# A change to a kernel

A Trainium2 kernel in raw Bass. Each change is traced through the code before it is run; then its result is given, and at the end why.

## The inputs

From the reference program:

~~~python
D_MODEL = 1024
BATCH = 1
SEQ = 1024
DEPTH = 1
CHUNK = 64
N_META = 16
Q_BLOCK = 128
C_CONV = D_MODEL // 2
CONV_K = 31
N_HEADS = D_MODEL // 128
QK_NOPE = 64
QK_ROPE = 32
V_DIM = 64
Q_LORA = 3 * D_MODEL // 8
KV_LORA = D_MODEL // 4
ROPE_THETA = 10000.0
D_ATTN = N_HEADS * V_DIM
D_MIX = C_CONV + D_ATTN
N_IN = 2 * C_CONV + Q_LORA + KV_LORA + QK_ROPE
N_GROUPS = 4
EXPERTS_PER_GROUP = 8
N_EXPERTS = N_GROUPS * EXPERTS_PER_GROUP
TOP_K = 2
D_EXPERT = D_MODEL // 4
MOE_BLOCK = 128
DEEPNORM_ALPHA = (2.0 * DEPTH) ** 0.25
DEEPNORM_BETA = (8.0 * DEPTH) ** -0.25
EPS = 1e-5
NEG_INF = -1e30
kernel_name = 'hybrid_conv_mla_hmoe_deepnorm'
~~~

The reference program's inputs, by name, type and shape:

~~~text
x: float32 [1, 1024, 1024]
meta_tokens: float32 [16, 1024]
ln_in_g: float32 [1024]
ln_in_b: float32 [1024]
w_in: float32 [1, 1024, 1696]
conv_w: float32 [1, 31, 512]
conv_b: float32 [1, 512]
conv_ln_g: float32 [1, 512]
conv_ln_b: float32 [1, 512]
q_norm_g: float32 [1, 384]
w_uq: float32 [1, 384, 768]
kv_norm_g: float32 [1, 256]
w_ukv: float32 [1, 256, 1024]
conv_out_g: float32 [1, 512]
attn_out_g: float32 [1, 512]
w_o: float32 [1, 1024, 1024]
ln1_g: float32 [1, 1024]
ln1_b: float32 [1, 1024]
w_rg: float32 [1, 1024, 4]
b_rg: float32 [1, 4]
w_re: float32 [1, 1024, 32]
b_re: float32 [1, 32]
w_gate: float32 [1, 32, 1024, 256]
w_up: float32 [1, 32, 1024, 256]
w_down: float32 [1, 32, 256, 1024]
ln2_g: float32 [1, 1024]
ln2_b: float32 [1, 1024]
~~~

## The kernel

This version passes the check below. Parts that the changes do not touch are left out, as marked.

~~~python
import concourse.bass as bass
from concourse import mybir
from contextlib import ExitStack
import numpy as np
F32 = mybir.dt.float32
I32 = mybir.dt.int32
ALU = mybir.AluOpType
ACT = mybir.ActivationFunctionType
AX = mybir.AxisListType
P = 128
D = 1024
T = 1024
NT = T // P
META = 16
KD = D // P
C = 512
NC4 = C // P
TAPS = 31
CHUNK = 64
H = 8
NOPE, ROPE, VD = 64, 32, 64
QK = NOPE + ROPE
QL, KVL = 384, 256
ZR = QL + KVL + ROPE
G, EG, E = 4, 8, 32
F = 256
MAXB = E + 2 * T // P - 1
ALPHA = float(np.float32(2.0 ** 0.25))
EPS = 1e-5
PAD = TAPS - 1 - META
UW = PAD + META + T
# ... lines 32 to 34 left out
K_ID = 0
K_TRI = K_ID + P
K_ONE = K_TRI + P
K_COS = K_ONE + P
K_SIN = K_COS + (NT + 1) * ROPE
K_IOTA = K_SIN + (NT + 1) * ROPE
K_MASK = K_IOTA + P
K_NEG = K_MASK + P
# ... lines 43 to 45 left out
K_EPS = K_MH + NT
K_END = K_EPS + 1
def constants():
# ... lines 49 to 52 left out
    half = ROPE // 2
# ... lines 54 to 75 left out
def inverse_root(pool, chain, const, out, var, scale):
    r, n = out.shape
    chain(pool.tensor_scalar(out, var, scale, EPS, ALU.mult, ALU.add))
    return pool.tensor_tensor(out, out, const[:r, K_MH:K_MH + n], ALU.pow)
def rows(t):
    return META if t == 0 else P
def col(t):
    return 0 if t == 0 else META + P * (t - 1)
def input_block(nc, a, ps, const, hT, u, h_dram, y_dram):
    ctx = ExitStack()
# ... lines 86 to 143 stand in the diff
            src = ps[:, half, :].rearrange("p (k t) -> p k t", t=P)[:, :, 0:r]
            dst = hT[:, 4 * half:4 * half + 4, col(t):col(t) + r]
            if half:
                ns.tensor_copy(dst, src).then_inc(done, 1)
            else:
                ns.activation(dst, src, ACT.Copy).then_inc(done, 1)
# ... lines 150 to 155 stand in the diff
                if j == 0:
                    nc.vector.tensor_tensor(u[:, :, PAD:PAD + META], ps[:, 2, 0:64].rearrange("p (c t) -> p c t", t=META),
                                            sg[:, 0, 0:64].rearrange("p (c t) -> p c t", t=META), ALU.mult).then_inc(u_done, 1)
                else:
# ... lines 160 to 220 stand in the diff
                if j == 0:
                    for c0 in range(NC4):
                        pe.wait_ge(w_in[c0], 16)
                        for part in range(2):
                            for k in range(KD):
                                w = w_c[:, c0, k * 2 * P + part * P:k * 2 * P + (part + 1) * P]
                                last = nc.tensor.matmul(ps[:, 2 + part, c0 * META:(c0 + 1) * META], w, hT[:, k, 0:META],
                                                        start=(k == 0), stop=(k == KD - 1))
                else:
                    at = META + 512 * n
                    for part in range(2):
                        for k in range(KD):
                            w = w_c[:, c, k * 2 * P + part * P:k * 2 * P + (part + 1) * P]
# ... lines 234 to 239 stand in the diff
    else:
        chain(nc.vector.scalar_tensor_tensor(acc[:, c, :], u[:, c, k:k + T], cw[:, c, k:k + 1], acc[:, c, :], ALU.mult, ALU.add))
def mixer_block(nc, a, ps, const, hT, u, acc, cw, qT, kT, v_all, v_meta, z, zT, q_t, k_t):
    ctx = ExitStack()
    with ctx:
        sb = lambda n, s, d=F32: ctx.enter_context(nc.sbuf_tensor(n, s, d))
        sem = lambda n: ctx.enter_context(nc.semaphore(n))
        w_z = sb("w_z", [P, KD, ZR])
        w_q = sb("w_q", [P, 3, H * QK])
        w_kv = acc[:, 2:4, :]
# ... lines 250 to 252 left out
        ra = sb("ra", [P, H, ROPE])
        rb = sb("rb", [P, H, ROPE])
        ka = sb("ka", [P, ROPE])
        kb = sb("kb", [P, ROPE])
        ident = const[:, K_ID:K_ID + P]
        w_ready, wz_ready, vm_in = sem("b_w"), sem("b_wz"), sem("b_vm")
# ... lines 259 to 264 stand in the diff
        @block.sync
        def _(sp):
            sp.dma_start(w_z[:, :, :], a["w_z"]).then_inc(wz_ready, 16)
            sp.dma_start(w_q[:, :, :], a["w_q"]).then_inc(w_ready, 16)
            sp.dma_start(w_kv[:, :, :], a["w_kv"]).then_inc(w_ready, 16)
            sp.dma_start(qg[:, :], a["qkv_g"]).then_inc(w_ready, 16)
# ... lines 271 to 279 left out
        def _(pool):
# ... lines 281 to 287 left out
            for t in range(NS):
                r = rows(t)
                c2 = const[:r, K_COS + ROPE * t:K_COS + ROPE * (t + 1)]
                s2 = const[:r, K_SIN + ROPE * t:K_SIN + ROPE * (t + 1)]
                half = ROPE // 2
                pool.wait_ge(z_sq, t + 1)
                for part, width in ((0, QL), (1, KVL)):
                    if part or t:
                        ins = inverse_root(pool, chain, const, rr[:r, t % 2, part:part + 1], ssq[:r, t % 2, part:part + 1], 1.0 / width)
                ins.then_inc(r_done, 1)
# ... lines 298 to 304 stand in the diff
                pool.tensor_tensor(k_t[:r, :, NOPE:NOPE + half], one(ka, 0), one(kb, half), ALU.subtract)
                pool.tensor_tensor(k_t[:r, :, NOPE + half:QK], one(kb, 0), one(ka, half), ALU.add).then_inc(roped, 1)
                if t >= 1:
                    pool.wait_ge(q_ev, 2 * t)
                    qr = q_t[:r, :, NOPE:QK]
                    many = lambda x: x.unsqueeze(1).broadcast_to([r, H, ROPE])
# ... lines 311 to 313 left out
                    pool.tensor_tensor(q_t[:r, :, NOPE + half:QK], rb[:r, :, 0:half], ra[:r, :, half:ROPE], ALU.add).then_inc(roped, 1)
        @block.scalar
        def _(act):
            for t in range(NS + 1):
                if t < NS:
                    r = rows(t)
# ... lines 320 to 326 stand in the diff
                    nc.scalar.activation(z[:r, QL:ZR], ps[:r, 1, 0:KVL + ROPE], ACT.Copy).then_inc(z_cp2, 1)
                    act.wait_ge(z_cp2, t + 1)
                    nc.scalar.activation(ps[:r, 1, 0:KVL], ps[:r, 1, 0:KVL], ACT.Square, accum_out=ssq[:r, t % 2, 1:2]).then_inc(z_sq, 1)
                if t >= 1:
                    e = t - 1
# ... lines 332 to 343 left out
                    nc.scalar.activation(k_t[:r, :, 0:NOPE], ps[:r, 6, :].rearrange("p (h d) -> p h d", d=NOPE), ACT.Copy,
                                         scale=rr[:r, e % 2, 1:2]).then_inc(k_ev, 1)
                    nc.scalar.activation(v_all[:r, e, :], ps[:r, 7, :], ACT.Copy, scale=rr[:r, e % 2, 1:2]).then_inc(v_ev, 1)
        taps = [(c, k) for c in range(2) for k in range(TAPS)]
        @block.vector
        def _(dve):
            done = 0
# ... lines 351 to 367 stand in the diff
                        for b in range(2):
                            nc.vector.tensor_copy(qT[:, 4 * b:4 * b + 4, P * (e - 1):P * e],
                                                  ps[:QK, 2 + b, :].rearrange("p (h t) -> p h t", t=P)).then_inc(tq_ev, 1)
                    dve.wait_ge(tk_mm, e + 1)
# ... lines 372 to 611 stand in the diff
    with ctx:
        sb = lambda n, s, d=F32: ctx.enter_context(nc.sbuf_tensor(n, s, d))
        sem = lambda n: ctx.enter_context(nc.semaphore(n))
        w_o = sb("wo", [P, KD, D])
        g_o = sb("g_o", [P, KD])
# ... lines 617 to 628 left out
        stats = sb("stats1", [P, 12])
        mv = sb("mv1", [P, 2])
        rstd = sb("rstd1", [P, 1])
        ident, ones = const[:, K_ID:K_ID + P], const[:, K_ONE:K_ONE + P]
        w_in, wo_folded = sem("d_w"), sem("d_folded")
# ... lines 634 to 639 left out
        h_in, h1_out, plink = sem("d_h_in"), sem("d_h1_out"), sem("d_plink")
        block = ctx.enter_context(nc.Block())
        @block.sync
        def _(sp):
# ... lines 644 to 663 left out
        def _(pool):
# ... lines 665 to 680 left out
        def _(dve):
            chain = Chain(dve, link)
            for n in range(2):
                at = slice(512 * n, 512 * (n + 1))
# ... lines 685 to 687 left out
            for n in range(2):
                at = slice(512 * n, 512 * (n + 1))
# ... lines 690 to 728 left out
        def _(act):
# ... lines 730 to 833 left out
        sb = lambda n, s, d=F32: ctx.enter_context(nc.sbuf_tensor(n, s, d))
        sem = lambda n: ctx.enter_context(nc.semaphore(n))
# ... lines 836 to 865 left out
        bias_in, link, args, exps, mset, counted, made, used, idx_mm = (sem("e_" + n) for n in
            ("bias", "link", "args", "exps", "M", "counted", "made", "used", "idx_mm"))
# ... lines 868 to 974 left out
        sb = lambda n, s, d=F32: ctx.enter_context(nc.sbuf_tensor(n, s, d))
        sem = lambda n: ctx.enter_context(nc.semaphore(n))
# ... lines 977 to 982 left out
        hT = sb("hT_e", [P, 2, P])
        y = sb("y_rows", [P, D])
        ident = const[:, K_ID:K_ID + P]
        (gu_in, dn_in, x_in, y_out, tx_mm, xT_a, xT_d, gu_mm, sg_done, hh_done, th_mm, hT_ev, dn_mm, y_a, y_d) = (
            sem("f_" + n) for n in ("gu_in", "dn_in", "x_in", "y_out", "tx_mm", "xT_a", "xT_d", "gu_mm", "sg", "hh", "th_mm",
                                    "hT_ev", "dn_mm", "y_a", "y_d"))
# ... lines 989 to 994 left out
            def load(e, at):
                sp.dma_start(gu_w[:, ds(at, WGU)], a["w_gate_up"][ds(e, 1), :, :].rearrange("a p n -> p (a n)")).then_inc(gu_in, 16)
# ... lines 997 to 1152 left out
        sb = lambda n, s, d=F32: ctx.enter_context(nc.sbuf_tensor(n, s, d))
        sem = lambda n: ctx.enter_context(nc.semaphore(n))
# ... lines 1155 to 1157 left out
        stats = sb("stats2", [P, 12])
        mv = sb("mv2", [P, 2])
        rstd = sb("rstd2", [P, 1])
        g_in, link, stats_done, rstd_done, gained, done, out_s, ah = (sem("g_" + n) for n in
            ("g_in", "link", "stats", "rstd", "gained", "done", "out", "ah"))
        y_in = [sem(f"g_y{t}") for t in range(NT)]
        plink = sem("g_plink")
# ... lines 1165 to 1206 left out
def program(nc, a, out):
    h_dram = nc.dram_tensor("h_dram", [T, D], F32, kind="Internal").ap()
    h1_dram = nc.dram_tensor("h1_dram", [T, D], F32, kind="Internal").ap()
    y_dram = nc.dram_tensor("y_dram", [MAXB * P, D], F32, kind="Internal").ap()
    ps = nc.alloc_psum_tensor("ps", [P, 8, 512], F32)
    with (nc.sbuf_tensor("const", [P, K_END], F32) as const, nc.sbuf_tensor("logits", [P, NT, G + E], F32) as logits,
          nc.sbuf_tensor("h1", [P, NT, D], F32) as h1):
        early, at = h1[:, :, :].rearrange("p t d -> p (t d)"), 0
# ... lines 1215 to 1222 left out
        u, cw, v_meta = piece(NC4, UW), piece(NC4, TAPS + 1), piece(H * VD)
        z, zT, q_t, k_t = piece(ZR), piece(5, P), piece(H, QK), piece(H, QK)
        assert at <= NT * D
        with nc.sbuf_tensor("acc", [P, NC4, T], F32) as acc, nc.sbuf_tensor("hT", [P, KD, META + T], F32) as hT:
# ... lines 1227 to 1231 left out
            with (nc.sbuf_tensor("qT", [QK, H, T], F32) as qT, nc.sbuf_tensor("kT", [QK, H, META + T], F32) as kT,
                  nc.sbuf_tensor("v_all", [P, NT + 1, H * VD], F32) as v_all):
# ... lines 1234 to 1249 left out
    w_in = i["w_in"][0]
# ... lines 1251 to 1258 left out
        "w_z": tile(w_in[:, 2 * C:]),
        "w_q": tile(i["w_uq"][0]),
        "w_kv": tile(kv),
# ... lines 1262 to 1278 left out
~~~

## The check

Each version is built for the chip and then run in the instruction-level simulator with its race detector on. The run must end, and the outputs must be finite and agree with the reference within bounds. A version can fail by a data race, a semaphore race, a deadlock, NaN or inf, wrong values, a read of memory that it has not written, or a refusal by the build. The simulator fills memory that was never written with NaN and refuses most reads of bytes that still belong to an earlier tile.

## Change 1, to the kernel above

~~~diff
--- before.py
+++ after.py
@@ -86,58 +86,67 @@
     with ctx:
         sb = lambda n, s, d=F32: ctx.enter_context(nc.sbuf_tensor(n, s, d))
         sem = lambda n: ctx.enter_context(nc.semaphore(n))
-        x_t = sb("x_t", [P, 2, D])
-        h_t = sb("h_t", [P, 2, D])
+        NS, NB = NT + 1, 4
+        x_t = sb("x_t", [P, NB, D])
+        h_t = sb("h_t", [P, NB, D])
         g_in = sb("g_in", [P, D])
         b_in = sb("b_in", [P, D])
         w_c = sb("w_c", [P, NC4, KD * 2 * P])
         sg = sb("sg", [P, 2, 512])
         stats = sb("stats", [P, 2, 12])
-        mv = sb("mv", [P, 2, 2])
-        rstd = sb("rstd", [P, 2, 1])
-        zeros = sb("zeros", [P, D])
+        mv = sb("mv", [P, NS, 2])
+        rstd = sb("rstd", [P, NS, 1])
         ident = const[:, K_ID:K_ID + P]
-        consts_in, w_in = sem("a_consts_in"), [sem(f"a_w_in{c}") for c in range(NC4)]
-        x_in = [sem("a_x_in0"), sem("a_x_in1")]
+        consts_in, gb_in, w_in = sem("a_consts_in"), sem("a_gb_in"), [sem(f"a_w_in{c}") for c in range(NC4)]
+        x_in = [sem(f"a_x_in{b}") for b in range(NB)]
         stats_done, rstd_done, normed, scaled, h_done = (sem("a_" + n) for n in ("stats", "rstd", "normed", "scaled", "h"))
-        h_out = [sem("a_h_out0"), sem("a_h_out1")]
+        h_out = [sem(f"a_h_out{b}") for b in range(NB)]
         transposed, hT_act, hT_dve = (sem("a_" + n) for n in ("transposed", "hT_act", "hT_dve"))
-        gate_done, sig_done, u_done, link = (sem("a_" + n) for n in ("gate", "sig", "u", "link"))
-        zeroed, plink, zeros_out = sem("a_zeroed"), sem("a_plink"), sem("a_zeros_out")
+        gate_done, sig_done, u_done, link, plink = (sem("a_" + n) for n in ("gate", "sig", "u", "link", "plink"))
         block = ctx.enter_context(nc.Block())
         units = [(0, 0)] + [(n, c) for n in range(2) for c in range(NC4)]
         @block.sync
         def _(sp):
+            def load(t):
+                if t >= NB:
+                    sp.wait_ge(normed, t - NB + 1)
+                src = a["meta_tokens"] if t == 0 else a["x"][0, P * (t - 1):P * t, :]
+                sp.dma_start(x_t[:rows(t), t % NB, :], src).then_inc(x_in[t % NB], 16)
+            def store(t):
+                sp.wait_ge(h_done, t + 1)
+                sp.dma_start(h_dram[P * (t - 1):P * t, :], h_t[:, t % NB, :]).then_inc(h_out[t % NB], 16)
+            load(0)
+            load(1)
             sp.dma_start(const[:, :], a["consts"]).then_inc(consts_in, 16)
-            for t in range(NT + 1):
-                if t >= 2:
-                    sp.wait_ge(normed, t - 1)
-                src = a["meta_tokens"] if t == 0 else a["x"][0, P * (t - 1):P * t, :]
-                sp.dma_start(x_t[:rows(t), t % 2, :], src).then_inc(x_in[t % 2], 16)
-                if t == 0:
-                    sp.dma_start(g_in[:, :], a["ln_in_g"].rearrange("(a n) -> a n", a=1).broadcast_to([P, D])).then_inc(consts_in, 16)
-                    sp.dma_start(b_in[:, :], a["ln_in_b"].rearrange("(a n) -> a n", a=1).broadcast_to([P, D])).then_inc(consts_in, 16)
-                if t >= 2:
-                    sp.wait_ge(h_done, t - 1)
-                    if t >= 3:
-                        sp.dma_start(h_dram[P * (t - 3):P * (t - 2), :], h_t[:, t % 2, :]).then_inc(h_out[t % 2], 16)
-            for t in (NT - 1, NT):
-                sp.wait_ge(h_done, t + 1)
-                sp.dma_start(h_dram[P * (t - 1):P * t, :], h_t[:, t % 2, :]).then_inc(h_out[t % 2], 16)
-            sp.wait_ge(h_out[0], 16 * (NT // 2))
-            sp.wait_ge(h_out[1], 16 * (NT // 2))
+            sp.dma_start(g_in[:, :], a["ln_in_g"].rearrange("(a n) -> a n", a=1).broadcast_to([P, D])).then_inc(gb_in, 16)
+            sp.dma_start(b_in[:, :], a["ln_in_b"].rearrange("(a n) -> a n", a=1).broadcast_to([P, D])).then_inc(gb_in, 16)
+            for t in range(2, NS):
+                load(t)
+                if t == 4:
+                    for c in range(NC4):
+                        sp.dma_start(w_c[:, c, :], a["w_conv_in"][:, c, :]).then_inc(w_in[c], 16)
+                if t > NB:
+                    store(t - NB)
+            for t in range(NS - NB, NS):
+                store(t)
+            for b in range(NB):
+                sp.wait_ge(h_out[b], 16 * (NT // NB))
+        def add_bias(pool, t):
+            r = rows(t)
+            pool.wait_ge(scaled, t + 1)
+            pool.tensor_tensor(h_t[:r, t % NB, :], h_t[:r, t % NB, :], b_in[:r, :], ALU.add).then_inc(h_done, 1)
         @block.gpsimd
         def _(pool):
             chain = Chain(pool, plink)
-            pool.memset(u[:, :, 0:PAD], 0.0).then_inc(zeroed, 1)
-            pool.memset(zeros[:, :], 0.0).then_inc(zeroed, 1)
-            pool.wait_ge(consts_in, 48)
-            for t in range(NT + 1):
+            pool.memset(u[:, :, 0:PAD], 0.0)
+            pool.wait_ge(consts_in, 16)
+            for t in range(NS):
                 r = rows(t)
                 pool.wait_ge(stats_done, t + 1)
-                inverse_root(pool, chain, const, rstd[:r, t % 2, :], mv[:r, t % 2, 1:2], 1.0).then_inc(rstd_done, 1)
-                pool.wait_ge(scaled, t + 1)
-                pool.tensor_tensor(h_t[:r, t % 2, :], h_t[:r, t % 2, :], b_in[:r, :], ALU.add).then_inc(h_done, 1)
+                inverse_root(pool, chain, const, rstd[:r, t, :], mv[:r, t, 1:2], 1.0).then_inc(rstd_done, 1)
+                if t >= 1:
+                    add_bias(pool, t - 1)
+            add_bias(pool, NS - 1)
         def take(eng, ns, t, half, done):
             r = rows(t)
             eng.wait_ge(transposed, t + 1)
@@ -150,6 +159,14 @@
         @block.vector
         def _(dve):
             chain = Chain(dve, link)
+            def statistics(t):
+                r = rows(t)
+                dve.wait_ge(x_in[t % NB], 16 * (t // NB + 1))
+                if t >= 2:
+                    dve.wait_ge(stats_done, t - 1)
+                nc.vector.bn_stats(stats[:r, t % 2, 0:6], x_t[:r, t % NB, 0:512])
+                chain(nc.vector.bn_stats(stats[:r, t % 2, 6:12], x_t[:r, t % NB, 512:1024]))
+                nc.vector.bn_aggr(mv[:r, t, :], stats[:r, t % 2, :]).then_inc(stats_done, 1)
             def gated(j):
                 n, c = units[j]
                 dve.wait_ge(sig_done, j + 1)
@@ -160,61 +177,64 @@
                     at = PAD + META + 512 * n
                     nc.vector.tensor_tensor(u[:, c, at:at + 512], ps[:, 2 + 2 * (j % 2), :], sg[:, j % 2, :],
                                             ALU.mult).then_inc(u_done, 1)
-            for t in range(NT + 1):
+            statistics(0)
+            for t in range(NS):
                 r = rows(t)
-                dve.wait_ge(x_in[t % 2], 16 * (t // 2 + 1))
-                chain(nc.vector.bn_stats(stats[:r, t % 2, 0:6], x_t[:r, t % 2, 0:512]))
-                chain(nc.vector.bn_stats(stats[:r, t % 2, 6:12], x_t[:r, t % 2, 512:1024]))
-                nc.vector.bn_aggr(mv[:r, t % 2, :], stats[:r, t % 2, :]).then_inc(stats_done, 1)
+                if t + 1 < NS:
+                    statistics(t + 1)
                 dve.wait_ge(rstd_done, t + 1)
-                dve.wait_ge(stats_done, t + 1)
-                if t >= 3:
-                    dve.wait_ge(h_out[t % 2], 16 * ((t - 1) // 2))
-                if t >= 2:
-                    dve.wait_ge(transposed, t - 1)
-                nc.vector.tensor_scalar(h_t[:r, t % 2, :], x_t[:r, t % 2, :], mv[:r, t % 2, 0:1], rstd[:r, t % 2, :],
+                if t >= NB:
+                    if t > NB:
+                        dve.wait_ge(h_out[t % NB], 16 * ((t - 1) // NB))
+                    dve.wait_ge(transposed, t - NB + 1)
+                nc.vector.tensor_scalar(h_t[:r, t % NB, :], x_t[:r, t % NB, :], mv[:r, t, 0:1], rstd[:r, t, :],
                                         ALU.subtract, ALU.mult).then_inc(normed, 1)
                 if t == 0:
-                    dve.wait_ge(consts_in, 48)
+                    dve.wait_ge(gb_in, 32)
                 dve.wait_ge(normed, t + 1)
-                nc.vector.tensor_tensor(h_t[:r, t % 2, :], h_t[:r, t % 2, :], g_in[:r, :], ALU.mult).then_inc(scaled, 1)
-                if t >= 1:
+                nc.vector.tensor_tensor(h_t[:r, t % NB, :], h_t[:r, t % NB, :], g_in[:r, :], ALU.mult).then_inc(scaled, 1)
+                if 1 <= t <= 5:
                     take(dve, nc.vector, t - 1, 1, hT_dve)
-            take(dve, nc.vector, NT, 1, hT_dve)
             for j in range(len(units)):
                 gated(j)
+                if j < 4:
+                    take(dve, nc.vector, 5 + j, 1, hT_dve)
         @block.scalar
         def _(act):
-            for c in range(NC4):
-                act.dma_start(w_c[:, c, :], a["w_conv_in"][:, c, :]).then_inc(w_in[c], 16)
-            act.wait_ge(zeroed, 2)
-            act.dma_start(y_dram[E * P:MAXB * P, :].rearrange("(b p) d -> p b d", p=P),
-                          zeros[:, :].unsqueeze(1).broadcast_to([P, MAXB - E, D])).then_inc(zeros_out, 16)
-            for t in range(NT + 1):
-                take(act, nc.scalar, t, 0, hT_act)
-            for j in range(len(units)):
+            def sigmoid(j):
                 act.wait_ge(gate_done, j + 1)
                 if j >= 2:
                     act.wait_ge(u_done, j - 1)
                 src, dst = (ps[:, 3, 0:64], sg[:, 0, 0:64]) if j == 0 else (ps[:, 3 + 2 * (j % 2), :], sg[:, j % 2, :])
                 nc.scalar.activation(dst, src, ACT.Sigmoid).then_inc(sig_done, 1)
-            act.wait_ge(zeros_out, 16)
+            for t in range(5):
+                take(act, nc.scalar, t, 0, hT_act)
+            for j in range(len(units)):
+                sigmoid(j)
+                if j < 4:
+                    take(act, nc.scalar, 5 + j, 0, hT_act)
         @block.tensor
         def _(pe):
-            pe.wait_ge(consts_in, 48)
-            for t in range(NT + 1):
+            def turn(t):
                 r = rows(t)
                 pe.wait_ge(h_done, t + 1)
                 if t >= 1:
                     pe.wait_ge(hT_act, t)
                     pe.wait_ge(hT_dve, t)
                 for k in range(KD):
-                    last = nc.tensor.transpose(ps[:, k // 4, (k % 4) * P:(k % 4) * P + r], h_t[:r, t % 2, k * P:(k + 1) * P],
+                    last = nc.tensor.transpose(ps[:, k // 4, (k % 4) * P:(k % 4) * P + r], h_t[:r, t % NB, k * P:(k + 1) * P],
                                                ident[:r, :r])
                 last.then_inc(transposed, 1)
-            pe.wait_ge(hT_act, NT + 1)
-            pe.wait_ge(hT_dve, NT + 1)
+            pe.wait_ge(consts_in, 16)
+            for t in range(5):
+                turn(t)
             for j, (n, c) in enumerate(units):
+                if n == 0 and c == 0:
+                    pe.wait_ge(hT_act, 5)
+                    pe.wait_ge(hT_dve, 5)
+                if n == 1 and c == 0:
+                    pe.wait_ge(hT_act, NS)
+                    pe.wait_ge(hT_dve, NS)
                 if j >= 2:
                     pe.wait_ge(u_done, j - 1)
                     pe.wait_ge(sig_done, j - 1)
@@ -234,6 +254,8 @@
                             last = nc.tensor.matmul(ps[:, 2 + 2 * (j % 2) + part, :], w, hT[:, k, at:at + 512],
                                                     start=(k == 0), stop=(k == KD - 1))
                 last.then_inc(gate_done, 1)
+                if j < 4:
+                    turn(5 + j)
 def tap(nc, chain, u, acc, cw, c, k):
     if k == 0:
         chain(nc.vector.tensor_scalar(acc[:, c, :], u[:, c, 0:T], cw[:, c, 0:1], cw[:, c, TAPS:TAPS + 1], ALU.mult, ALU.add))
@@ -259,6 +281,7 @@
         folded, z_mm, z_sq, z_copied, z_cp2, r_done = (sem("b_" + n) for n in ("folded", "z", "z_sq", "z_cp", "z_cp2", "r"))
         zT_mm, zT_a, zT_d = (sem("b_" + n) for n in ("zT_mm", "zT_a", "zT_d"))
         q_mm, kv_mm, q_ev, k_ev, v_ev, roped = (sem("b_" + n) for n in ("q_mm", "kv_mm", "q_ev", "k_ev", "v_ev", "roped"))
+        kr_used = sem("b_kr_used")
         tq_mm, tk_mm, tq_ev, tk_ev, pl, vl = (sem("b_" + n) for n in ("tq_mm", "tk_mm", "tq_ev", "tk_ev", "pl", "vl"))
         block = ctx.enter_context(nc.Block())
         NS = NT + 1
@@ -298,7 +321,8 @@
                 pool.wait_ge(z_cp2, t + 1)
                 kr = z[:r, QL + KVL:ZR]
                 pool.tensor_tensor(ka[:r, :], kr, c2, ALU.mult)
-                chain(pool.tensor_tensor(kb[:r, :], kr, s2, ALU.mult))
+                pool.tensor_tensor(kb[:r, :], kr, s2, ALU.mult).then_inc(kr_used, 1)
+                pool.wait_ge(kr_used, t + 1)
                 if t >= 1:
                     pool.wait_ge(tk_mm, t)
                 one = lambda x, lo: x[:r, lo:lo + half].unsqueeze(1).broadcast_to([r, H, half])
@@ -320,7 +344,7 @@
                     act.wait_ge(z_mm, t + 1)
                     if t:
                         act.wait_ge(zT_mm, t)
-                        act.wait_ge(roped, 1 if t == 1 else 2 * t - 2)
+                        act.wait_ge(kr_used, t)
                         nc.scalar.activation(z[:r, 0:QL], ps[:r, 0, 0:QL], ACT.Copy).then_inc(z_copied, 1)
                         act.wait_ge(z_copied, t)
                         nc.scalar.activation(ps[:r, 0, 0:QL], ps[:r, 0, 0:QL], ACT.Square, accum_out=ssq[:r, t % 2, 0:1])
@@ -351,17 +375,9 @@
             dve.wait_ge(w_ready, 64)
             dve.wait_ge(wz_ready, 16)
             chain = Chain(dve, vl)
-            for t in range(NS + 1):
-                if t < NS:
-                    r = rows(t)
-                    dve.wait_ge(zT_mm, t + 1)
-                    if t >= 1:
-                        dve.wait_ge(kv_mm, t)
-                    if t:
-                        nc.vector.tensor_copy(zT[:, 0:3, 0:r], ps[:, 2, 0:3 * P].rearrange("p (k t) -> p k t", t=P)[:, :, 0:r]).then_inc(zT_d, 1)
-                    nc.vector.tensor_copy(zT[:, 3:5, 0:r], ps[:, 3, 0:2 * P].rearrange("p (k t) -> p k t", t=P)[:, :, 0:r]).then_inc(zT_a, 1)
-                if t >= 1 and t <= NS:
-                    e = t - 1
+            for t in range(NS + 2):
+                if t >= 2:
+                    e = t - 2
                     r = rows(e)
                     if e:
                         dve.wait_ge(tq_mm, e)
@@ -372,240 +388,290 @@
                     for b in range(2):
                         nc.vector.tensor_copy(kT[:, 4 * b:4 * b + 4, col(e):col(e) + r],
                                               ps[:QK, 6 + b, :].rearrange("p (h t) -> p h t", t=P)[:, :, 0:r]).then_inc(tk_ev, 1)
-                upto = len(taps) * (t + 1) // (NS + 1)
+                if t < NS:
+                    r = rows(t)
+                    dve.wait_ge(zT_mm, t + 1)
+                    if t >= 1:
+                        dve.wait_ge(kv_mm, t)
+                        nc.vector.tensor_copy(zT[:, 0:3, 0:r], ps[:, 2, 0:3 * P].rearrange("p (k t) -> p k t", t=P)[:, :, 0:r]).then_inc(zT_d, 1)
+                    nc.vector.tensor_copy(zT[:, 3:5, 0:r], ps[:, 3, 0:2 * P].rearrange("p (k t) -> p k t", t=P)[:, :, 0:r]).then_inc(zT_a, 1)
+                upto = len(taps) * (t + 1) // (NS + 2)
                 while done < upto:
                     tap(nc, chain, u, acc, cw, *taps[done])
                     done += 1
         @block.tensor
         def _(pe):
+            def latents(t):
+                r, lo = rows(t), col(t)
+                if t:
+                    pe.wait_ge(z_sq, t)
+                    for k in range(KD):
+                        nc.tensor.matmul(ps[:r, 0, 0:QL], hT[:, k, lo:lo + r], w_z[:, k, 0:QL], start=(k == 0), stop=(k == KD - 1))
+                for k in range(KD):
+                    last = nc.tensor.matmul(ps[:r, 1, 0:KVL + ROPE], hT[:, k, lo:lo + r], w_z[:, k, QL:ZR],
+                                            start=(k == 0), stop=(k == KD - 1))
+                last.then_inc(z_mm, 1)
+            def heads_turned(t):
+                r = rows(t)
+                pe.wait_ge(roped, 2 * t + 1)
+                pe.wait_ge(zT_d, min(t + 1, NT))
+                pe.wait_ge(zT_a, min(t + 2, NS))
+                if t:
+                    pe.wait_ge(q_ev, 2 * t)
+                    for h in range(H):
+                        last = nc.tensor.transpose(ps[:QK, 2 + h // 4, (h % 4) * P:(h % 4 + 1) * P], q_t[:r, h, :], ident[:r, :r])
+                    last.then_inc(tq_mm, 1)
+                pe.wait_ge(k_ev, t + 1)
+                pe.wait_ge(v_ev, t + 1)
+                for h in range(H):
+                    last = nc.tensor.transpose(ps[:QK, 6 + h // 4, (h % 4) * P:(h % 4) * P + r], k_t[:r, h, :], ident[:r, :r])
+                last.then_inc(tk_mm, 1)
+            def project(t):
+                r = rows(t)
+                if t == 0:
+                    pe.wait_ge(folded, 5)
+                else:
+                    pe.wait_ge(zT_d, t)
+                    if t >= 2:
+                        pe.wait_ge(q_ev, 2 * (t - 1))
+                    for b in range(2):
+                        for k in range(3):
+                            last = nc.tensor.matmul(ps[:r, 4 + b, 0:4 * QK], zT[:, k, 0:r], w_q[:, k, 4 * QK * b:4 * QK * (b + 1)],
+                                                    start=(k == 0), stop=(k == 2))
+                    last.then_inc(q_mm, 1)
+                pe.wait_ge(zT_a, t + 1)
+                if t:
+                    pe.wait_ge(tk_ev, 2 * t)
+                for b in range(2):
+                    for k in range(2):
+                        last = nc.tensor.matmul(ps[:r, 6 + b, :], zT[:, 3 + k, 0:r], w_kv[:, k, 512 * b:512 * (b + 1)],
+                                                start=(k == 0), stop=(k == 1))
+                last.then_inc(kv_mm, 1)
+            def latents_turned(t):
+                r = rows(t)
+                if t >= 3:
+                    pe.wait_ge(tq_ev, 2 * (t - 2))
+                if t:
+                    pe.wait_ge(z_copied, t)
+                    for k in range(3):
+                        nc.tensor.transpose(ps[:, 2, k * P:k * P + r], z[:r, k * P:(k + 1) * P], ident[:r, :r])
+                pe.wait_ge(z_cp2, t + 1)
+                if t >= 1:
+                    pe.wait_ge(zT_a, t)
+                for k in range(2):
+                    last = nc.tensor.transpose(ps[:, 3, k * P:k * P + r], z[:r, QL + k * P:QL + (k + 1) * P], ident[:r, :r])
+                last.then_inc(zT_mm, 1)
             pe.wait_ge(wz_ready, 16)
-            for s in range(NS + 1):
+            for s in range(NS + 2):
                 if s < NS:
-                    r, at = rows(s), col(s)
-                    if s:
-                        pe.wait_ge(z_sq, s)
-                        for k in range(KD):
-                            nc.tensor.matmul(ps[:r, 0, 0:QL], hT[:, k, at:at + r], w_z[:, k, 0:QL], start=(k == 0), stop=(k == KD - 1))
-                    for k in range(KD):
-                        last = nc.tensor.matmul(ps[:r, 1, 0:KVL + ROPE], hT[:, k, at:at + r], w_z[:, k, QL:ZR],
-                                                start=(k == 0), stop=(k == KD - 1))
-                    last.then_inc(z_mm, 1)
-                if s >= 1:
-                    e = s - 1
-                    r = rows(e)
-                    if e == 0:
-                        pe.wait_ge(folded, 5)
-                    if e:
-                        pe.wait_ge(zT_d, e)
-                        if e >= 2:
-                            pe.wait_ge(q_ev, 2 * (e - 1))
-                        for b in range(2):
-                            for k in range(3):
-                                last = nc.tensor.matmul(ps[:r, 4 + b, 0:4 * QK], zT[:, k, 0:r], w_q[:, k, 4 * QK * b:4 * QK * (b + 1)],
-                                                        start=(k == 0), stop=(k == 2))
-                        last.then_inc(q_mm, 1)
-                    pe.wait_ge(zT_a, e + 1)
-                    if e:
-                        pe.wait_ge(tk_ev, 2 * e)
-                    for b in range(2):
-                        for k in range(2):
-                            last = nc.tensor.matmul(ps[:r, 6 + b, :], zT[:, 3 + k, 0:r], w_kv[:, k, 512 * b:512 * (b + 1)],
-                                                    start=(k == 0), stop=(k == 1))
-                    last.then_inc(kv_mm, 1)
+                    latents(s)
+                if s >= 2:
+                    heads_turned(s - 2)
+                if 1 <= s <= NS:
+                    project(s - 1)
                 if s < NS:
-                    r = rows(s)
-                    if s >= 3:
-                        pe.wait_ge(tq_ev, 2 * (s - 2))
-                    if s:
-                        pe.wait_ge(z_copied, s)
-                        for k in range(3):
-                            nc.tensor.transpose(ps[:, 2, k * P:k * P + r], z[:r, k * P:(k + 1) * P], ident[:r, :r])
-                    pe.wait_ge(z_cp2, s + 1)
-                    for k in range(2):
-                        last = nc.tensor.transpose(ps[:, 3, k * P:k * P + r], z[:r, QL + k * P:QL + (k + 1) * P], ident[:r, :r])
-                    last.then_inc(zT_mm, 1)
-                if s >= 1:
-                    e = s - 1
-                    r = rows(e)
-                    pe.wait_ge(roped, 1 if e == 0 else 2 * e + 1)
-                    if s < NS:
-                        pe.wait_ge(zT_a, s + 1)
-                        pe.wait_ge(zT_d, s)
-                    if e:
-                        pe.wait_ge(q_ev, 2 * e)
-                        for h in range(H):
-                            last = nc.tensor.transpose(ps[:QK, 2 + h // 4, (h % 4) * P:(h % 4 + 1) * P], q_t[:r, h, :], ident[:r, :r])
-                        last.then_inc(tq_mm, 1)
-                    pe.wait_ge(k_ev, e + 1)
-                    pe.wait_ge(v_ev, e + 1)
-                    for h in range(H):
-                        last = nc.tensor.transpose(ps[:QK, 6 + h // 4, (h % 4) * P:(h % 4) * P + r], k_t[:r, h, :], ident[:r, :r])
-                    last.then_inc(tk_mm, 1)
+                    latents_turned(s)
+def attention_units():
+    units = []
+    for i in range(NT):
+        heads = 1024 // (P * (i + 1)) if i != 2 else 2
+        units += [(i, h, heads) for h in range(0, H, heads)]
+    return units
 def attention_block(nc, ps, const, u, acc, cw, qT, kT, v_all, v_meta, o_all, p, pT):
     ctx = ExitStack()
     with ctx:
         sb = lambda n, s, d=F32: ctx.enter_context(nc.sbuf_tensor(n, s, d))
         sem = lambda n: ctx.enter_context(nc.semaphore(n))
-        m_s = sb("m_s", [P, H, META])
+        m_s = sb("m_s", [P, NT, H, META])
         m_p = sb("m_p", [P, H, META])
         m_pT = sb("m_pT", [P, P])
-        m_max = sb("m_max", [P, H])
-        r_max = sb("r_max", [P, 2])
-        bias = sb("bias", [P, H])
+        m_neg = sb("m_neg", [P, NT, H])
+        r_max = sb("r_max", [P, 2, H])
+        bias = sb("bias", [P, 2, H])
         sums = sb("sums", [P, 2, H])
         m_sums = sb("m_sums", [P, H])
         inv = sb("inv", [P, H])
         scale = float(np.float32(QK ** -0.5))
         ident = const[:, K_ID:K_ID + P]
-        units = [(i, h) for i in range(NT) for h in range(H)]
+        units = attention_units()
         NU = len(units)
-        (m_mm, m_copied, m_maxed, s_mm, biased, exp_done, t_mm, ev_act, ev_dve, pv_mm, m_arg, m_exp, m_t, m_tc, o_mm,
-         o_done, link) = (sem("c_" + n) for n in ("m_mm", "m_copied", "m_maxed", "s_mm", "biased", "exp", "t_mm", "ev_act",
-                                                  "ev_dve", "pv_mm", "m_arg", "m_exp", "m_t", "m_tc", "o_mm", "o_done", "link"))
+        first = [n for n, (i, h, _) in enumerate(units) if h == 0] + [NU]
+        (m_mm, m_copied, s_mm, biased, exp_done, t_mm, ev_act, ev_dve, pv_mm, m_arg, m_exp, m_t, m_tc, o_mm,
+         o_done, sums_done, link) = (sem("c_" + n) for n in ("m_mm", "m_copied", "s_mm", "biased", "exp", "t_mm", "ev_act",
+                                                             "ev_dve", "pv_mm", "m_arg", "m_exp", "m_t", "m_tc", "o_mm",
+                                                             "o_done", "sums_done", "link"))
         block = ctx.enter_context(nc.Block())
-        def dve_evacs(n):
-            return sum(i >= 4 for i, _ in units[:n])
+        at = lambda i, h: h * (512 if i == 2 else P * (i + 1))
+        pair = lambda n: ps[:, 2 * (n % 3):2 * (n % 3) + 2, :].rearrange("p b n -> p (b n)")
+        def blocks_of(n):
+            i, _, heads = units[n]
+            return [(h, k) for h in range(heads) for k in range(i + 1)]
+        two_banks = lambda n: len(blocks_of(n)) > 4
+        dve_evacs = lambda n: sum(two_banks(m) for m in range(n))
         @block.tensor
         def _(pe):
             def scores(n):
-                i, h = units[n]
-                if n >= 2:
-                    pe.wait_ge(exp_done, n - 1)
+                i, h0, heads = units[n]
+                if n >= 3:
+                    pe.wait_ge(ev_act, n - 2)
+                    if dve_evacs(n - 2):
+                        pe.wait_ge(ev_dve, dve_evacs(n - 2))
                 keys = P * (i + 1)
-                for lo in range(0, keys, 512):
-                    hi = min(lo + 512, keys)
-                    bank = 2 * (n % 2) + lo // 512
-                    last = nc.tensor.matmul(ps[:, bank, 0:hi - lo], qT[:, h, P * i:P * (i + 1)], kT[:, h, META + lo:META + hi],
-                                            start=True, stop=(hi < keys))
-                    if hi == keys:
-                        last = nc.tensor.matmul(ps[:, bank, hi - lo - CHUNK:hi - lo], const[0:1, K_MASK:K_MASK + P],
-                                                const[0:1, K_NEG:K_NEG + CHUNK], start=False, stop=True)
+                for h in range(heads):
+                    for lo in range(0, keys, 512):
+                        hi = min(lo + 512, keys)
+                        dst = pair(n)[:, at(i, h) + lo:at(i, h) + hi]
+                        last = nc.tensor.matmul(dst, qT[:, h0 + h, P * i:P * (i + 1)], kT[:, h0 + h, META + lo:META + hi],
+                                                start=True, stop=(hi < keys))
+                        if hi == keys:
+                            last = nc.tensor.matmul(pair(n)[:, at(i, h) + hi - CHUNK:at(i, h) + hi], const[0:1, K_MASK:K_MASK + P],
+                                                    const[0:1, K_NEG:K_NEG + CHUNK], start=False, stop=True)
                 last.then_inc(s_mm, 1)
-            def meta_scores(i):
-                if i >= 2:
-                    pe.wait_ge(m_tc, i - 1)
-                for h in range(H):
-                    last = nc.tensor.matmul(ps[:, 7, META * h:META * (h + 1)], qT[:, h, P * i:P * (i + 1)], kT[:, h, 0:META],
-                                            start=True, stop=True)
-                last.then_inc(m_mm, 1)
             def transposes(n):
-                i, h = units[n]
+                i, _, _ = units[n]
                 pe.wait_ge(exp_done, n + 1)
-                if n >= 1:
-                    pe.wait_ge(ev_act, n)
-                    if dve_evacs(n):
-                        pe.wait_ge(ev_dve, dve_evacs(n))
-                for k in range(i + 1):
-                    last = nc.tensor.transpose(ps[:, 4 + k // 4, (k % 4) * P:(k % 4 + 1) * P], p[:, n % 2, k * P:(k + 1) * P], ident)
+                for b, (h, k) in enumerate(blocks_of(n)):
+                    last = nc.tensor.transpose(pair(n)[:, b * P:(b + 1) * P], p[:, n % 2, at(i, h) + k * P:at(i, h) + (k + 1) * P], ident)
                 last.then_inc(t_mm, 1)
             def values(n):
-                i, h = units[n]
+                i, h0, heads = units[n]
+                if h0 == 0 and i >= 1:
+                    meta_values(i - 1)
                 pe.wait_ge(ev_act, n + 1)
-                if i >= 4:
+                if two_banks(n):
                     pe.wait_ge(ev_dve, dve_evacs(n + 1))
-                if h == 0 and i >= 1:
-                    pe.wait_ge(o_done, i)
-                for k in range(i + 1):
-                    last = nc.tensor.matmul(ps[:, 6, VD * h:VD * (h + 1)], pT[:, n % 2, k, :], v_all[:, k + 1, VD * h:VD * (h + 1)],
-                                            start=(h == 0 and k == 0), stop=False, skip_group_check=True)
+                for b, (h, k) in enumerate(blocks_of(n)):
+                    at_v = slice(VD * (h0 + h), VD * (h0 + h + 1))
+                    last = nc.tensor.matmul(ps[:, 6 + i % 2, at_v], pT[:, n % 2, b, :], v_all[:, k + 1, at_v],
+                                            start=(h0 == 0 and b == 0), stop=False, skip_group_check=True)
                 last.then_inc(pv_mm, 1)
-                if h == H - 1:
+                if h0 + heads == H:
                     pe.wait_ge(m_exp, i + 1)
-                    pe.wait_ge(m_copied, min(i + 2, NT))
-                    nc.tensor.transpose(ps[:, 7, 0:P], m_p[:, :, :].rearrange("p h k -> p (h k)"), ident).then_inc(m_t, 1)
-                    pe.wait_ge(m_tc, i + 1)
-                    nc.tensor.matmul(ps[:, 6, :], m_pT[:, :], v_meta[:, :], start=False, stop=True,
-                                     skip_group_check=True).then_inc(o_mm, 1)
-            meta_scores(0)
+                    if i >= 1:
+                        pe.wait_ge(o_done, i)
+                    nc.tensor.transpose(ps[:, 6 + (i + 1) % 2, 0:P], m_p[:, :, :].rearrange("p h k -> p (h k)"), ident).then_inc(m_t, 1)
+            def meta_values(i):
+                pe.wait_ge(m_tc, i + 1)
+                nc.tensor.matmul(ps[:, 6 + i % 2, :], m_pT[:, :], v_meta[:, :], start=False, stop=True,
+                                 skip_group_check=True).then_inc(o_mm, 1)
+            for i in range(NT):
+                for h in range(H):
+                    last = nc.tensor.matmul(ps[:, 6 + i // 4, P * (i % 4) + META * h:P * (i % 4) + META * (h + 1)],
+                                            qT[:, h, P * i:P * (i + 1)], kT[:, h, 0:META], start=True, stop=True)
+                if i % 4 == 3:
+                    last.then_inc(m_mm, 1)
             scores(0)
-            for n, (i, h) in enumerate(units):
-                if h == H - 1 and i + 1 < NT:
-                    meta_scores(i + 1)
-                if n + 1 < NU:
-                    scores(n + 1)
+            scores(1)
+            pe.wait_ge(m_copied, 2)
+            for n in range(NU):
                 transposes(n)
+                if n + 2 < NU:
+                    scores(n + 2)
                 if n >= 1:
                     values(n - 1)
             values(NU - 1)
+            meta_values(NT - 1)
         @block.scalar
         def _(act):
-            for n, (i, h) in enumerate(units):
-                if h == 0:
-                    act.wait_ge(m_mm, i + 1)
-                    if i >= 1:
-                        act.wait_ge(m_arg, i)
-                    nc.scalar.activation(m_s[:, :, :], ps[:, 7, 0:P].rearrange("p (h k) -> p h k", k=META), ACT.Copy).then_inc(m_copied, 1)
-                    if i >= 2:
-                        act.wait_ge(o_done, i - 1)
+            def exps(n):
+                i, h0, heads = units[n]
+                if h0 == 0 and i >= 2:
+                    act.wait_ge(o_done, i - 1)
                 act.wait_ge(biased, n + 1)
                 if n >= 2:
                     act.wait_ge(t_mm, n - 1)
                 keys = P * (i + 1)
-                src = ps[:, 2 * (n % 2):2 * (n % 2) + 2, :].rearrange("p b n -> p (b n)")[:, 0:keys]
-                nc.scalar.activation(p[:, n % 2, 0:keys], src, ACT.Exp, bias=bias[:, h:h + 1], scale=scale,
-                                     accum_out=sums[:, i % 2, h:h + 1]).then_inc(exp_done, 1)
-                if h == H - 1:
+                for h in range(heads):
+                    last = nc.scalar.activation(p[:, n % 2, at(i, h):at(i, h) + keys], pair(n)[:, at(i, h):at(i, h) + keys], ACT.Exp,
+                                                bias=bias[:, i % 2, h0 + h:h0 + h + 1], scale=scale,
+                                                accum_out=sums[:, i % 2, h0 + h:h0 + h + 1])
+                last.then_inc(exp_done, 1)
+                if h0 + heads == H:
                     act.wait_ge(m_arg, i + 1)
                     nc.scalar.activation(m_p[:, :, :], m_p[:, :, :], ACT.Exp).then_inc(m_exp, 1)
+            def meta_copy(i):
+                act.wait_ge(m_t, i + 1)
+                if i >= 1:
+                    act.wait_ge(o_mm, i)
+                nc.scalar.activation(m_pT[:, :], ps[:, 6 + (i + 1) % 2, 0:P], ACT.Copy).then_inc(m_tc, 1)
+            for half in range(2):
+                act.wait_ge(m_mm, half + 1)
+                nc.scalar.activation(m_s[:, 4 * half:4 * half + 4, :, :].rearrange("p t h k -> p (t h k)"), ps[:, 6 + half, :],
+                                     ACT.Copy).then_inc(m_copied, 1)
+            exps(0)
+            for n, (i, h0, _) in enumerate(units):
+                if n + 1 < NU:
+                    exps(n + 1)
                 act.wait_ge(t_mm, n + 1)
                 if n >= 2:
                     act.wait_ge(pv_mm, n - 1)
-                m = min(4, i + 1)
-                nc.scalar.activation(pT[:, n % 2, 0:m, :].rearrange("p k t -> p (k t)"), ps[:, 4, 0:m * P], ACT.Copy).then_inc(ev_act, 1)
-                if h == 0 and i >= 1:
-                    act.wait_ge(m_t, i)
-                    nc.scalar.activation(m_pT[:, :], ps[:, 7, 0:P], ACT.Copy).then_inc(m_tc, 1)
-            act.wait_ge(m_t, NT)
-            nc.scalar.activation(m_pT[:, :], ps[:, 7, 0:P], ACT.Copy).then_inc(m_tc, 1)
+                m = min(4, len(blocks_of(n)))
+                nc.scalar.activation(pT[:, n % 2, 0:m, :].rearrange("p k t -> p (k t)"), pair(n)[:, 0:m * P], ACT.Copy).then_inc(ev_act, 1)
+                if h0 == 0 and i >= 1:
+                    meta_copy(i - 1)
+            meta_copy(NT - 1)
         taps = [(c, k) for c in (2, 3) for k in range(TAPS)]
         @block.vector
         def _(dve):
             chain = Chain(dve, link)
+            def maxima(n):
+                i, h0, heads = units[n]
+                dve.wait_ge(s_mm, n + 1)
+                keys = P * (i + 1)
+                if heads == 1:
+                    src = pair(n)[:, 0:keys].unsqueeze(1)
+                else:
+                    src = pair(n).rearrange("p (h k) -> p h k", k=at(i, 1))[:, 0:heads, 0:keys]
+                chain(nc.vector.reduce_max(r_max[:, n % 2, 0:heads], src, AX.X))
+                if h0 == 0 and i >= 2:
+                    dve.wait_ge(exp_done, first[i - 1])
+                hs = slice(h0, h0 + heads)
+                nc.vector.scalar_tensor_tensor(bias[:, i % 2, hs], r_max[:, n % 2, 0:heads], -scale, m_neg[:, i, hs],
+                                               ALU.mult, ALU.min).then_inc(biased, 1)
+                if h0 + heads == H:
+                    dve.wait_ge(biased, n + 1)
+                    if i >= 1:
+                        dve.wait_ge(m_t, i)
+                        dve.wait_ge(sums_done, i)
+                    nc.vector.scalar_tensor_tensor(m_p[:, :, :], m_s[:, i, :, :], scale,
+                                                   bias[:, i % 2, :].unsqueeze(2).broadcast_to([P, H, META]),
+                                                   ALU.mult, ALU.add).then_inc(m_arg, 1)
             def finish(i):
-                dve.wait_ge(m_exp, i + 1)
-                chain(nc.vector.reduce_sum(m_sums[:, :], m_p[:, :, :], AX.X))
-                dve.wait_ge(exp_done, H * (i + 1))
+                dve.wait_ge(sums_done, i + 1)
                 chain(nc.vector.tensor_tensor(m_sums[:, :], m_sums[:, :], sums[:, i % 2, :], ALU.add))
                 chain(nc.vector.reciprocal(inv[:, :], m_sums[:, :]))
                 dve.wait_ge(o_mm, i + 1)
                 nc.vector.tensor_tensor(o_all[:, i, :].rearrange("p (h d) -> p h d", d=VD),
-                                        ps[:, 6, :].rearrange("p (h d) -> p h d", d=VD),
+                                        ps[:, 6 + i % 2, :].rearrange("p (h d) -> p h d", d=VD),
                                         inv[:, :].unsqueeze(2).broadcast_to([P, H, VD]), ALU.mult).then_inc(o_done, 1)
-            def evacuate(n):
-                i, h = units[n]
-                if i >= 4:
+            def meta_sums(i):
+                dve.wait_ge(m_exp, i + 1)
+                if i >= 1:
+                    dve.wait_ge(o_done, i)
+                nc.vector.reduce_sum(m_sums[:, :], m_p[:, :, :], AX.X).then_inc(sums_done, 1)
+            dve.wait_ge(m_copied, 2)
+            chain(nc.vector.reduce_max(m_neg[:, :, :], m_s[:, :, :, :], AX.X))
+            chain(nc.vector.tensor_scalar(m_neg[:, :, :], m_neg[:, :, :], -scale, None, ALU.mult))
+            maxima(0)
+            done = 0
+            for n, (i, h0, heads) in enumerate(units):
+                if i >= 1 and h0 == 0:
+                    meta_sums(i - 1)
+                if n + 1 < NU:
+                    maxima(n + 1)
+                if two_banks(n):
                     dve.wait_ge(t_mm, n + 1)
                     if n >= 2:
                         dve.wait_ge(pv_mm, n - 1)
-                    nc.vector.tensor_copy(pT[:, n % 2, 4:i + 1, :].rearrange("p k t -> p (k t)"), ps[:, 5, 0:(i - 3) * P]).then_inc(ev_dve, 1)
-            done = 0
-            for n, (i, h) in enumerate(units):
-                if h == 0:
-                    dve.wait_ge(m_copied, i + 1)
-                    nc.vector.reduce_max(m_max[:, :], m_s[:, :, :], AX.X).then_inc(m_maxed, 1)
-                dve.wait_ge(s_mm, n + 1)
-                keys = P * (i + 1)
-                src = ps[:, 2 * (n % 2):2 * (n % 2) + 2, :].rearrange("p b n -> p (b n)")[:, 0:keys]
-                chain(nc.vector.reduce_max(r_max[:, n % 2:n % 2 + 1], src, AX.X))
-                if h == 0:
-                    dve.wait_ge(m_maxed, i + 1)
-                    if i >= 1:
-                        dve.wait_ge(exp_done, n)
-                nc.vector.tensor_scalar(bias[:, h:h + 1], r_max[:, n % 2:n % 2 + 1], m_max[:, h:h + 1], -scale,
-                                        ALU.max, ALU.mult).then_inc(biased, 1)
-                if h == H - 1:
-                    dve.wait_ge(biased, n + 1)
-                    nc.vector.scalar_tensor_tensor(m_p[:, :, :], m_s[:, :, :], scale, bias[:, :].unsqueeze(2).broadcast_to([P, H, META]),
-                                                   ALU.mult, ALU.add).then_inc(m_arg, 1)
-                if n >= 1:
-                    evacuate(n - 1)
-                if h == 2 and i >= 1:
+                    m = len(blocks_of(n))
+                    nc.vector.tensor_copy(pT[:, n % 2, 4:m, :].rearrange("p k t -> p (k t)"), pair(n)[:, 512:m * P]).then_inc(ev_dve, 1)
+                if i >= 1 and n == first[i] + 1:
                     finish(i - 1)
                 upto = len(taps) * (n + 1) // NU
                 while done < upto:
                     tap(nc, chain, u, acc, cw, *taps[done])
                     done += 1
-            evacuate(NU - 1)
+            meta_sums(NT - 1)
             finish(NT - 1)
 def merge_block(nc, a, ps, const, acc, o_all, h_dram, h1, h1_dram, logits):
     ctx = ExitStack()
~~~

### Trace

1. Diff, in order.
 - Input block setup: `x_t`, `h_t` go from 2 to 4 slots; `mv`, `rstd` get one slot per tile; `zeros` and its DMA into `y_dram` go; `gb_in` is split from `consts_in`.
 - Input sync: `load`/`store` over 4 slots; `w_c` loads move here.
 - Input pool: `add_bias` lags one tile.
 - Input vector: `statistics` runs one tile ahead; tiles 5 to 8 are taken between units.
 - Input scalar and tensor: turns 5 to 8 interleave with units 0 to 3.
 - Mixer: `kr_used` replaces a `roped` wait; the PE and vector loops become NS + 2 long, with head transposes one stage later.
 - Attention: several heads per unit, three score pairs (banks 0 to 5), output banks 6 and 7 alternating, meta scores up front.

2. Input slots. `load(t)` waits `normed >= t-3`, so tile t-4 has been read. NS = 9: slot 0 takes tiles 0, 4, 8 and `x_in[0]` is waited at 16, 32, 48. Load t+4 follows a wait that needed load t, so fills do not mix. `h_t` at t=4 waits `transposed` 1 (tile 0 is never stored); t=5 waits `h_out[1] >= 16` (store 1) and `transposed` 2; t=8 waits `h_out[0] >= 16` (store 4) and `transposed` 5. Final waits are 16*(8//4) = 32, two stores per slot. The counts agree.

3. Is the LN ring free of a cycle? At vector t=1, `take(0)` needs `transposed` 1, hence `h_done` 1, hence pool's `add_bias(0)` at its t=1. That follows `stats_done` 2, issued at vector t=0. At sync t=5, `load(5)` needs `normed` 2, then store 1 goes out; vector t=5 needs that store. Sync t=8 needs `normed` 5, which needs only store 1. Nothing circles. Pool no longer waits for `b_in` itself, but `scaled` comes after vector's `gb_in >= 32`, which covers both DMAs. `stats[t%2]` is guarded by `stats_done >= t-1`; `mv` is never reused.

4. Turns and units. PE turns 0 to 4, then unit 0 waits hT 5. Units 1 to 4 read columns 16 to 527, tiles 1 to 4. Turn 5 after unit 0 needs `hT` 5; turn 6 after unit 1 needs take(5), which follows `gated(0)` and `sigmoid(0)`, both fed by unit 0. Unit 5 waits 9, and take(8) follows gated(3), fed by unit 3. Turns use banks 0 and 1, units 2 to 5. `consts_in >= 16` precedes the identity and pool's `K_MH` read.

5. Removed waits include `zeroed`, `zeros_out`. The `u` memset has no increment now, and covers only 0:PAD, which no writer of this block touches (gates start at PAD); readers come in the next block. `y_dram` blocks 32 to 46 are no longer zeroed here. The expert and gather lines that decide whether those rows are read unwritten are left out; no guess is made. Space: slots add 16 KiB, zeros give back 4. The block then holds about 76 KiB beside about 88 of const, logits, h1, acc and hT, against about 208 usable.

6. Mixer, `kr_used`. The old wait meant that pool's k rope of tile t-1 had finished. ACT at t overwrites `z`; pool's two reads of `kr` end at `kb`, increment t, so `kr_used >= t` covers that. ka precedes kb on the same cores and partitions; the Trainium skill's GPSIMD page says a core takes instruction N+1 after its share of N, so kb's completion covers ka. Did the old wait also guard `k_t` and `q_t`, since roping waited `tk_mm`? Those ACT waits (332 to 343) are left out; at t=9 the `roped` wait did not run at all, yet e=8 still wrote `k_t`, so it could not have been the only guard there.

7. Mixer PE order at s: latents(s), heads_turned(s-2), project(s-1), latents_turned(s). For s=2: heads_turned(0) waits `roped` 1, `zT_d` 1, `zT_a` 2, so banks 2 and 3 are drained of tile 1; `k_ev` 1 is ACT iteration 1. project(1) waits `tk_ev` 2, produced at the head of vector iteration 2, before that iteration's `zT` copy. latents_turned(2) is then free. For s=5: heads_turned(3) needs `roped` 7 (pool t=3, whose `tk_mm` 3 came at s=4); latents_turned(5) waits `tq_ev` 6, tiles 1 to 3, vector iteration 5's first work. Last, s=10: heads_turned(8) needs `roped` 17 = 1+16, `zT_d` 8, `zT_a` 9. Bank 3 at s=1 is closed by project(0)'s wait for `zT_a` 1, which the added `pe.wait_ge(zT_a, t)` repeats. `zT` reuse waits `kv_mm`. Taps: 62*11//11 = 62.

8. Attention shapes. Unit counts are 1, 2, 4, 4, 8, 8, 8, 8 = 43. Blocks per unit: 8, 8, 6, 8, 5, 6, 7, 8, so every unit has two banks and `pT` needs at most 8. For i=2 the stride is 512, ending at 896. Each score matmul stays in one bank; a later head's start clears a bank's bits only after the former head's mask matmul. `reduce_max` sees [P, heads, keys] into [P, heads]. Bias: min(-s*rmax, -s*mmax) equals the former -s*max.

9. Pairs. scores(n) waits `ev_act` n-2 and `dve_evacs(n-2)`: unit n-3, same pair. transposes(n) overwrite scores after `exp_done` n+1, itself after `biased`, so both readers have finished. ACT empties the first bank, vector the second. `p[n%2]` waits `t_mm` n-1; `pT` waits `pv_mm` n-1.

10. Output banks. Tile i accumulates in 6+i%2; one start clears the bank's bits, as the Trainium skill's PSUM page describes, and other heads overwrite then add. The m transpose goes to the other bank after `o_done` i; for i=0 that bank is covered by `m_copied` 2. `meta_values(i)` precedes the next tile's start and waits `m_tc`, so ACT's read of that other bank is over.

11. First trips. Vector n=1: meta_sums(0) needs `m_exp` 1; maxima(2) needs `m_t` 1, from values(0) at PE n=1 after scores(3), needing only unit 0's evacuations. PE n=2: values(1) runs meta_values(0), with `m_tc` 1 from ACT n=1. Vector n=2: finish(0) needs `o_mm` 1, arriving there. ACT n=2: exps(3) needs `o_done` 1, then PE n=3 proceeds. Middle tiles have at least 4 units and more slack. The end runs meta_copy(7), meta_values(7), finish(7).

12. Does finish read `sums` too early, its `exp_done` wait being gone? Vector's copy of unit first[i]-1 waited `t_mm`, and PE raised that after `exp_done` of the same unit; the last tile has t_mm 43. `sums` reuse waits `o_done` i-1; `bias[i%2]` reuse waits `exp_done` first[i-1]; `m_p` waits `m_t` and `sums_done`; `m_pT` waits `o_mm`.

13. No fault follows from the printed lines. The riskiest new access is the alternating use of banks 6 and 7 for output and m transpose, closed by `pe.wait_ge(o_done, i)` and `pe.wait_ge(m_tc, i + 1)`. The residual doubt is the unzeroed tail of `y_dram`, decided out of view. The forecast is a pass.

Verdict before the run: it passes the check (chance of passing: 76 in 100).

### Result

The version passed the check.

## Why change 1 passed

A near version deadlocked:

~~~text
DeadlockException: Deadlock detected!
simulate(): machine quiescent with 21 timeline(s) still parked — deadlock:
  core 0 I-266: parked on SemWait { wait: SyncWait { sync_type: semaphore, id: 119, ant_name: Some("a_transposed"), wait_mode: sem_ge_imm, wait_value: Some(8), wait_reg: None }, receive_overhead_ns: 7 }
  core 0 I-304: parked on SemWait { wait: SyncWait { sync_type: semaphore, id: 119, ant_name: Some("a_transposed"), wait_mode: sem_ge_imm, wait_value: Some(8), wait_reg: None }, receive_overhead_ns: 8 }
[cut]
~~~

From that version to this one:

~~~diff
--- before.py
+++ after.py
@@ -194,9 +194,10 @@
                 dve.wait_ge(normed, t + 1)
                 nc.vector.tensor_tensor(h_t[:r, t % NB, :], h_t[:r, t % NB, :], g_in[:r, :], ALU.mult).then_inc(scaled, 1)
-                if t >= 1:
+                if 1 <= t <= 5:
                     take(dve, nc.vector, t - 1, 1, hT_dve)
-            take(dve, nc.vector, NT, 1, hT_dve)
             for j in range(len(units)):
                 gated(j)
+                if j < 4:
+                    take(dve, nc.vector, 5 + j, 1, hT_dve)
         @block.scalar
         def _(act):
@@ -207,8 +208,10 @@
                 src, dst = (ps[:, 3, 0:64], sg[:, 0, 0:64]) if j == 0 else (ps[:, 3 + 2 * (j % 2), :], sg[:, j % 2, :])
                 nc.scalar.activation(dst, src, ACT.Sigmoid).then_inc(sig_done, 1)
-            for t in range(NS):
+            for t in range(5):
                 take(act, nc.scalar, t, 0, hT_act)
             for j in range(len(units)):
                 sigmoid(j)
+                if j < 4:
+                    take(act, nc.scalar, 5 + j, 0, hT_act)
         @block.tensor
         def _(pe):
~~~

The easiest place to break is the order of turns, units and takes in `input_block`. PE does `turn(0)` to `turn(4)`, then one more turn after each of units 0 to 3. Turn 7 therefore follows unit 2, which waits `u_done` 1 and `sig_done` 1.

In the near version the vector queue ran `take` for all tiles before `gated(0)`, and the scalar queue all nine takes before `sigmoid(0)`. Turns 5 and 6 stand behind only units 0 and 1, which wait for neither semaphore, so `transposed` reached 7. Both engines then stood at `take(7)`, whose `eng.wait_ge(transposed, t + 1)` wants 8. Unit 2 waited for work queued behind those takes, and turn 7 stood behind unit 2. The message shows two waits on `a_transposed` at 8. It does not name the engines, but the two `take(7)` waits are the only ones at that value: the vector loop's own wait on `transposed` goes no higher than 5.

Here both queues follow PE: `gated(j)` and `sigmoid(j)` come first, then the take of tile 5 + j, under `if j < 4:`. Unit 2's wait is met by unit 0's gate, and take(8) follows `gated(3)` before unit 5 waits for `hT_act` and `hT_dve` at `NS`.

The rule comes from the code: each engine's program order, joined by these semaphore waits, must have no cycle.

On a chip. No chip run of this version is shown, and a pass in the simulator leaves that open.

The trace in hindsight. The forecast was right. Step 4 decided it: it paired turn 6 with take(5) behind `gated(0)` and `sigmoid(0)`, and take(8) with `gated(3)`. One claim in step 3 is false: "Sync t=8 needs `normed` 5, which needs only store 1". `normed` 5 is raised by tile 4, where `if t > NB:` fails, so no store is needed; `normed` 6 is the first to need store 1. Steps 5 and 6 rested partly on left-out lines; for the simulator the result settles the unzeroed `y_dram` tail and the guard of `k_t`. Step 13 ranked banks 6 and 7 as riskiest, while the near version failed in the loops of step 4.

To carry over. When a change interleaves one engine's producing steps with later work that waits on its consumers, write out the program order of every consumer queue and check that none waits for a later step before issuing the work which that step stands behind.
